# A change to a kernel

A Trainium2 kernel in raw Bass. Each change is traced through the code before it is run; then its result is given, and at the end why.

## The inputs

From the reference program:

~~~python
D_MODEL = 1024
BATCH = 1
SEQ = 512
DEPTH = 2
CHUNK = 64
RMS_EPS = 1e-6
DN_WIDTH = D_MODEL // 2
DN_DHEAD = 128
DN_HEADS = DN_WIDTH // DN_DHEAD
DN_CONV = 4
SA_WIDTH = D_MODEL // 4
SA_DHEAD = 64
SA_HEADS = SA_WIDTH // SA_DHEAD
SA_DKV = SA_DHEAD
IDX_HEADS = 4
IDX_DHEAD = 64
IDX_TOPK_MAX = 256
Q_BLOCK = 128
HG_WIDTH = D_MODEL // 4
HG_DHEAD = 64
HG_HEADS = HG_WIDTH // HG_DHEAD
D_MIX = DN_WIDTH + SA_WIDTH + HG_WIDTH
D_FF = 2816
FFN_CONV = 3
SPLIT_SIZES = (DN_WIDTH, DN_WIDTH, DN_WIDTH, DN_WIDTH, DN_HEADS, DN_HEADS,
               SA_WIDTH, SA_DKV, SA_DKV, IDX_HEADS * IDX_DHEAD, IDX_DHEAD, IDX_HEADS,
               HG_WIDTH, HG_WIDTH, HG_WIDTH, HG_WIDTH)
D_IN = sum(SPLIT_SIZES)
SPLIT_POINTS = tuple(int(p) for p in np.cumsum(SPLIT_SIZES)[:-1])
HEAD_DIM = 64
LRU_WIDTH = D_MODEL // 2
LRU_BLOCKS = LRU_WIDTH // HEAD_DIM
SB_HEADS = D_MODEL // 256
FOX_HEADS = D_MODEL // 256
SB_WIDTH = SB_HEADS * HEAD_DIM
CONV_WIDTH = 4
LRU_C = 8.0
def setup_inputs(seed=0):
    out = dict(first_inputs(seed))
    for name, value in second_inputs(seed + 1).items():
        if name != "x":
            out[name + "_2"] = value
    return out
def setup_inputs(seed=0):
    import zlib
    import numpy as np
    out = dict(_drawn_inputs(seed))
    spreads = {}
    factors = {'hg_lb': 7.337,
     'hg_norm': 2.996,
     'b_fgate_2': 34.216,
     'conv_b_2': 2.889,
     'b_rgate_2': 57.214,
     'b_igate_2': 32.888,
     'g_qk_2': 3.513}
    for name, (base, spread) in spreads.items():
        noise = np.random.default_rng([zlib.crc32(name.encode()), seed]).standard_normal(out[name].shape)
        drawn = base * np.exp(spread * noise) if base else spread * noise
        out[name] = __import__('jax').numpy.asarray(drawn.astype(out[name].dtype))
    for name, factor in factors.items():
        out[name] = (out[name] * factor).astype(out[name].dtype)
    return out
~~~

## The kernel

This version passes the check below. Parts that the changes do not touch are left out, as marked.

~~~python
from contextlib import ExitStack
import math
import numpy as np
import concourse.bass as bass
from concourse import mybir
ALU = mybir.AluOpType
ACT = mybir.ActivationFunctionType
F32 = mybir.dt.float32
FR = mybir.dt.float32r
U32 = mybir.dt.uint32
AX = mybir.AxisListType.X
ENGINES = ("pe", "act", "dve", "pool", "sp")
# ... lines 13 to 37 left out
    rows, cols = weights.shape[0], width(weights)
# ... lines 39 to 42 left out
        self.edge, self.used, self.warm, self.ahead = edge, 0.0, False, []
# ... lines 44 to 57 left out
        self.mode, self.loaded, self.moving, self.ends, self.last, self.floor = None, {}, {}, {}, 0.0, floor
# ... lines 59 to 67 left out
        mode, key, _, _ = s.tile
# ... lines 69 to 72 left out
        mode, key, rows, cols = s.tile
# ... lines 74 to 90 left out
        self.sem, self.by, self.load, self.rests, self.n = None, 0, None, False, None
    def then_inc(self, sem, n):
        if n:
            value = self.queue.program.value
            value[sem] = value.get(sem, 0) + n
            self.sem, self.by = sem, n
            return sem, value[sem]
class Queue:
    def __init__(self, program, lane, eng):
        self.program, self.eng, self.sem, self.waits = program, eng, f"{lane}_{eng}", []
    def wait_ge(self, *pairs):
        self.waits += flat(list(pairs))
    def put(self, issue, cost, tables=None):
        s = Step(self, issue, self.waits, cost, tables)
        s.section = self.program.section
        self.waits = []
        self.program.steps.append(s)
        return s
# ... lines 109 to 112 left out
    def matmul(self, out, lhsT, rhs, **kw):
        records, n, m = 1 if lhsT.dtype == FR else 2, width(rhs), width(lhsT)
        s = self.put(lambda e: e.matmul(out, lhsT, rhs, **kw), records * max(records * n, 2 * m) / 2.4)
        s.tile, s.records, s.size = tile_of(lhsT, out), records, n
        s.out, s.stop = out, kw["stop"]
        return s
    def transpose(self, out, x, ident):
        s = self.put(lambda e: e.transpose(out, x, ident), 2 * width(x) / 2.4)
        s.tile, s.records, s.size = tile_of(x, out), 1, width(ident)
        s.out, s.stop = out, True
        return s
    def activation(self, out, x, func, **kw):
        tables = (kw.pop("table"),) if "table" in kw else TABLES.get(func)
        kw = {k: v for k, v in kw.items() if v is not None}
        cost = 60 + 0.88 * width(out) + 90 * ("scale" in kw and not isinstance(kw["scale"], float))
        return self.put(lambda e: e.activation(out, x, func, **kw), cost, tables)
    def tensor_tensor(self, out, a, b, op):
        return self.vector(lambda e: e.tensor_tensor(out, a, b, op), width(out))
    def scalar_tensor_tensor(self, out, a, scalar, b, op0, op1):
        return self.vector(lambda e: e.scalar_tensor_tensor(out, a, scalar, b, op0, op1), width(out), 125.0)
    def tensor_scalar(self, out, a, s1, s2, op0, *op1):
        return self.vector(lambda e: e.tensor_scalar(out, a, s1, s2, op0, *op1), width(out), 110.0, 0.8)
    def tensor_copy(self, out, a):
        return self.vector(lambda e: e.tensor_copy(out, a), width(out), 65.0, 0.8)
# ... lines 137 to 148 left out
    def memset(self, out, value):
        return self.vector(lambda e: e.memset(out, value), width(out) / 2)
# ... lines 151 to 158 left out
        self.pe, self.act, self.dve, self.pool, self.sp = (Queue(program, name, e) for e in ENGINES)
# ... lines 160 to 171 left out
    def lane(self, name):
        if name not in self.lanes:
            self.lanes[name] = Lane(self, name)
        return self.lanes[name]
# ... lines 176 to 178 left out
        s.n, s.next = n, []
# ... lines 180 to 194 left out
    clock, ready, later = ({e: x() for e in engines} for x in (float, list, list))
# ... lines 196 to 279 left out
    seen = {}
    for s in queue:
        need = {}
        for sem, value in s.waits:
# ... lines 284 to 287 left out
        for sem, value in need.items():
# ... lines 289 to 293 left out
class Slot:
    def __init__(self, ap=None, sem=None):
        self.ap, self.sem, self.free, self.full = ap, sem, [], None
class Turn:
    def __init__(self, slots):
        self.slots, self.n = slots, 0
    def next(self):
        self.n += 1
        return self.slots[(self.n - 1) % len(self.slots)]
# ... lines 303 to 347 left out
P = 128
S = 512
# ... lines 350 to 361 left out
    at = 0
# ... lines 363 to 380 left out
    same = (r // 64) == (c // 64)
    r6, c6 = r % 64, np.arange(64)[None, :]
    a = np.zeros((128, NCONST), np.float32)
    def put(name, m, k=0):
        a[:, CONST[name] + k:CONST[name] + k + m.shape[1]] = m
# ... lines 386 to 430 left out
        self.stat = [Slot(self.place(f"stat{i}", [P, 12])) for i in range(2)]
# ... lines 432 to 446 left out
        at = self.top
# ... lines 448 to 464 left out
    def lane(self, name):
        return self.program.lane(name)
    def place(self, name, shape, dtype=F32, at=None):
        n = (4 * int(np.prod(shape[1:])) + 31) // 32 * 32
        if at is None:
            at = self.top
            self.top += n
        assert at + n <= 229344, (name, at, n)
        return self.nc.alloc_sbuf_tensor_at(name, shape, dtype, offset=at)
    def k(self, name, n=128, i=0):
        at = CONST[name] + i
        return self.con[:, at:at + n]
    def k2(self, name, n=128, i=0):
        at = CONST2[name] + i
        return self.con2[:, at:at + n]
    def p1(self, l, name, i=0, n=1):
        at = l * W1 + COL1[name] + i
        return self.small[:, at:at + n]
    def p2(self, l, name, i=0, n=1):
        at = 2 * W1 + l * W2 + COL2[name] + i
        return self.small[:, at:at + n]
def chunk(mem, src, cols, parts=None):
# ... lines 487 to 494 left out
    r.free = [w.lo_ready]
# ... lines 496 to 515 left out
def product(mem, dram, cols, xh, xl, x_ready, bank, chunks=(8,), modulate=False):
# ... lines 517 to 521 left out
        w.free = [done]
# ... lines 523 to 530 left out
        w.free = [w.done]
# ... lines 532 to 539 left out
        w.free = [w.done]
# ... lines 541 to 547 left out
        t.free = [half.free for half in t.half]
# ... lines 549 to 555 left out
        t.free = [squared]
# ... lines 557 to 564 left out
        b.done = q.pe.matmul(b.ap[:, j:j + 1], t.ap[:, P * n:P * n + P], mem.k("ones", 1), start=start and n == 0, stop=stop and j == blocks[-1]).then_inc(q.pe.sem, 1)
    t.free = [b.done]
# ... lines 567 to 575 left out
    b.free = [mean]
# ... lines 577 to 588 left out
        laid = q.pe.matmul(to.ap[:, P * j:P * j + P], r[:, j - a:j - a + 1].to_broadcast([P, P]), mem.k("ident"), start=True, stop=True).then_inc(q.pe.sem, 1)
    stat.free, to.free, to.laid = [laid], [], laid
# ... lines 591 to 598 left out
    b.free = [s.then_inc(q.pe.sem, 1)]
# ... lines 600 to 605 left out
def normed(mem, gain, shift=None, mod_ready=None):
    used = []
    for i in range(NT):
        mem.h_ready[i] = [None, None]
# ... lines 610 to 649 left out
        mem.r[h] = half_rstd(mem, h, mem.banks[5])
def start(mem):
    q, A, eps = mem.norm, mem.A, mem.eps
    mem.eps_set = []
    for n, v in enumerate((EPS, math.log(128.0 ** -0.5), 1.0)):
        mem.eps_set.append(q.pool.memset(eps[:, n:n + 1], v).then_inc(q.pool.sem, 1))
    one = q.pool.memset(mem.acc.ap[:, 0:P], 1.0).then_inc(q.pool.sem, 1)
    q.act.wait_ge(one)
    mem.spinner_set = q.act.activation(mem.spinner[:, :], mem.acc.ap[:, 0:P], ACT.Copy).then_inc(q.act.sem, 1)
    mem.acc.free = [mem.spinner_set]
    mem.spinner_set = [mem.spinner_set, q.pool.memset(mem.program.zeros[:, :].bitcast(F32), 0.0).then_inc(q.pool.sem, 1)]
    preload_ln(mem)
    w = mem.weights
    mem.x_ready = [[None, None] for _ in range(NT)]
# ... lines 664 to 672 left out
    mem.small_in = w.sp.dma_start(mem.small[:, :], A["small"]).then_inc("small_in", 16)
# ... lines 674 to 680 left out
        mem.r[h] = half_rstd(mem, h, b)
# ... lines 682 to 684 left out
    mem.con1_in = mem.weights.sp.dma_start(mem.con[:, 384:], mem.A["con"][:, 384:]).then_inc("con1_in", 16)
    q.act.wait_ge(mem.small_in, mem.h_ready[NT - 1])
    mem.c_ready = q.act.activation(mem.cact[:, :], mem.small[:, 2 * (W1 + W2):2 * (W1 + W2) + 8], ACT.Silu).then_inc(q.act.sem, 1)
# ... lines 688 to 711 left out
    mem.bounds = [[t[:, 16:18], t[:, 18:20], t[:, 20:22]], [t[:, 2:4], t[:, 4:6], t[:, 6:8]]]
    mem.bounds_ready = [rest, minus, least, first]
# ... lines 714 to 733 left out
        (g, g_ready), (v, v_ready) = sides
# ... lines 735 to 741 left out
        lo = q.dve.tensor_tensor(mem.al[:, f, :], g.ap[:, :], mem.ah[:, f, :].bitcast(F32), ALU.subtract).then_inc(q.dve.sem, 1)
        g.free, v.free = [lo], [s]
        mem.a_ready[f] = [hi, lo]
# ... lines 745 to 749 left out
        done = [first.pop(0) if first else product(mem, mem.A["up2"][l, j, f * 2 + n], P, mem.hh, mem.hl, mem.h_ready, b, modulate=True)
                for n, b in enumerate((g, u))]
        q.act.wait_ge(done[0], t.free)
        s = q.act.activation(t.ap[:, :], g.ap[:, :], ACT.Silu).then_inc(q.act.sem, 1)
        g.free = [s]
        q.dve.wait_ge(s, done[1])
        s = q.dve.tensor_tensor(t.ap[:, :], u.ap[:, :], t.ap[:, :], ALU.mult).then_inc(q.dve.sem, 1)
        u.free = [s]
# ... lines 758 to 760 left out
        lo = q.dve.tensor_tensor(mem.al[:, f, :], t.ap[:, :], mem.ah[:, f, :].bitcast(F32), ALU.subtract).then_inc(q.dve.sem, 1)
        t.free = [lo]
        mem.a_ready[f] = [hi, lo]
def down(mem, dram, xh, xl, x_ready, chunks, take, halved=1, spare=None, norm=True):
# ... lines 765 to 774 left out
        blocks, sums = (2 * h, 2 * h + 1), mem.banks[7]
# ... lines 776 to 790 left out
    def take(i, b, done, h=None):
# ... lines 792 to 798 left out
        b.free = [s]
        m_ready[i] = [s, s] if h is None else [s, None] if h == 0 else [m_ready[i][0], s]
    return take
def add_x(mem, gain, mod_ready, last=False):
    tmp = Turn(mem.tmps[:3])
    def take(i, b, done, h=None):
# ... lines 805 to 807 left out
        b.free = [s]
# ... lines 809 to 824 left out
        columns = []
# ... lines 826 to 897 left out
        w.free = [done]
def transposes(mem, q, b, blocks, wait):
    for n, x in enumerate(blocks):
        q.pe.wait_ge(wait, b.free)
        s = q.pe.transpose(b.ap[0:width(x), P * n:P * n + x.shape[0]], x, mem.k("ident")).then_inc(q.pe.sem, 1 if n == len(blocks) - 1 else 0)
    return s
# ... lines 904 to 910 left out
    lo = q.pool.tensor_tensor(t.fr[:, :], t.ap[:, :], high.ap[:, :].bitcast(F32), ALU.subtract).then_inc(q.pool.sem, 1)
    q.pe.wait_ge(hi, b.free, mem.spinner_set, mem.same64_set)
    m = q.pe.matmul(b.ap[:, :], ones[:, :], high.ap[:, :], start=True, stop=False).then_inc(q.pe.sem, 1)
    high.free = [m, lo]
# ... lines 915 to 920 left out
    b.free, t.free = [log], []
    q.act.wait_ge(log)
    return q.act.activation(t.ap[:, :], t.ap[:, :], ACT.Exp, scale=-0.5).then_inc(q.act.sem, 1)
def to_mix(mem, q, i, y, y_ready, gain, r, r_ready, t, times=None, times_ready=None):
# ... lines 925 to 933 left out
    lo = q.dve.tensor_tensor(mem.hl[:, i, :], t.ap[:, :], mem.hh[:, i, :].bitcast(F32), ALU.subtract).then_inc(q.dve.sem, 1)
    t.free = [lo]
    mem.mix_ready[i] = [hi, lo]
def run(mem):
    A = mem.A
    mem.modulation = modulation_steps(mem)
    mem.out_done = []
    start(mem)
    for l in range(DEPTH):
        mem.program.section = "first", l
        mixer1(mem, l)
        mem.program.section = None
# ... lines 946 to 950 left out
    for l in range(DEPTH):
        while mem.mod_ready[l][2] is None:
            next(mem.modulation, None)
        for j in range(3):
            ready = mem.mod_ready[l][j]
# ... lines 956 to 971 left out
def layout1(mem, at):
    def put(name, shape, dtype=F32):
        nonlocal at
        t = mem.place(name, shape, dtype, at)
        at += (4 * int(np.prod(shape[1:])) + 31) // 32 * 32
        return t
    first = at
    mem.pairs = []
    for p in range(2):
# ... lines 981 to 986 left out
        v.wk = mem.place(f"dwk{p}", [P, 2, S], F32, k_at)
        v.u0 = mem.place(f"du0{p}", [P, 2, 4, P], F32, v_at)
        v.kdec = put(f"dkd{p}", [P, 2, 4, P])
        v.qk = put(f"dqk{p}", [P, 8, 64])
        v.s = Turn([Slot(put(f"ds{p}{i}", [P, 2, P])) for i in range(2)])
        v.u = Turn([Slot(put(f"du{p}{i}", [P, 2, P])) for i in range(2)])
        if p == 0:
            mem.sz = mem.place("sz", [P, 4, S], F32, k_at)
# ... lines 995 to 1009 stand in the diff
    mem.ast = [Slot(put(f"ast{i}", [P, 8])) for i in range(6)]
    mem.hq, mem.hk, mem.hb, mem.hg = (mem.place(n, [P, 2, S], F32, 16512 + 4096 * i) for i, n in enumerate(("hq", "hk", "hb", "hg")))
    mem.hi = put("hi", [P, 4, 256])
    mem.he, mem.ht = mem.acc, Turn([mem.mod_sum, Slot(put("ht", [P, S]))])
    mem.ha, mem.hkd = Slot(put("ha", [P, 8, 64])), Slot(put("hkd", [P, 4, P]))
    mem.hs = Slot(put("hs", [P, 64, 7]))
    mem.hgl = put("hgl", [P, 2, 8])
    assert at <= 229344 - 4096, at
    mem.m_mix = mem.place("m_mix", [P, NT, S], F32, first)
def mixer1(mem, l):
    A, B, tmps = mem.A, mem.banks, mem.tmps
    before = list(mem.x_ready)
    x_free = normed(mem, lambda i: mem.p1(l, "mix_pre", i))
    parked = [None] * NT
    if l:
        for i in range(NT):
            q = mem.output
# ... lines 1027 to 1032 stand in the diff
    early = {u: (b, done) for u, b, done in zip(first, (B[0], B[1], B[7]), projections)}
    rest(mem, B[5])
    if not l:
        parameters(mem)
    def project(u):
        if u in early:
            return early[u]
        b = dense.next()
        done = product(mem, tiles[u], P, mem.hh, mem.hl, mem.h_ready, b)
        projections.append(done)
        return b, done
    def spread(x, n):
        return x.unsqueeze(2).to_broadcast([x.shape[0], x.shape[1], n])
    def rep(m, n):
        return m.unsqueeze(1).to_broadcast([m.shape[0], n, m.shape[1]])
# ... lines 1048 to 1054 stand in the diff
    def gates():
        q, t = mem.lane("gates"), tmps[0]
        b, done = project(21)
        q.dve.wait_ge(done)
        k1 = q.dve.tensor_copy(mem.ki[0:64, :], b.ap[0:64, :]).then_inc(q.dve.sem, 1)
# ... lines 1060 to 1073 stand in the diff
        q.dve.wait_ge(turned, mem.small_in)
        x = q.dve.tensor_tensor(g4["x"], bj[:, :, 8:12], dt, ALU.add).then_inc(q.dve.sem, 1)
        q.act.wait_ge(wi, x)
        s = q.act.activation(g4["beta"], bj[:, :, 4:8], ACT.Exp, scale=-1.0).then_inc(q.act.sem, 1)
# ... lines 1078 to 1081 left out
        beta = q.dve.reciprocal(G["beta"], G["beta"]).then_inc(q.dve.sem, 1)
# ... lines 1083 to 1096 left out
        lo = q.dve.tensor_tensor(G["glo"].bitcast(FR), G["g"], G["ghi"], ALU.subtract).then_inc(q.dve.sem, 1)
# ... lines 1098 to 1108 left out
        sums = q.dve.tensor_copy(mem.gs[:, 128:160], b.ap[:, 0:32]).then_inc(q.dve.sem, 1)
# ... lines 1110 to 1115 left out
        bexp = q.dve.tensor_tensor(G["bexp"], G["eG"], G["beta"], ALU.mult).then_inc(q.dve.sem, 1)
# ... lines 1117 to 1119 left out
        kdf = q.act.activation(G["kdf"], G["kdf"], ACT.Exp).then_inc(q.act.sem, 1)
# ... lines 1121 to 1151 left out
    def dn_prepare(p, d, gt):
# ... lines 1153 to 1217 left out
        for x in range(8):
            for h in range(2):
                r0 = slice(64 * h, 64 * h + 64)
# ... lines 1221 to 1223 left out
        MT = q.act.activation(bMT.ap[:, :, :], cols(b), ACT.Copy).then_inc(q.act.sem, 1)
        b.free = [MT]
        X, Z, Y = bA, bB, bC
# ... lines 1227 to 1229 left out
        xs = q.dve.tensor_tensor(X.ap[:, :, :], X.ap[:, :, :], rep(mem.k("eye", 64), 8), ALU.add).then_inc(q.dve.sem, 1)
# ... lines 1231 to 1234 left out
        zs = q.pool.tensor_tensor(Z.ap[:, :, :], Z.ap[:, :, :], rep(mem.k("eye", 64), 8), ALU.add).then_inc(q.pool.sem, 1)
        def squares(b, lhs, rhs, wait):
            for x in range(8):
                for h in range(2):
                    r0 = slice(64 * h, 64 * h + 64)
# ... lines 1240 to 1248 left out
        for n in range(5):
            w, b = 2 << n, prep.next()
            some = lambda b: b.ap[:, 0:256].rearrange("p (x c s) -> p x c s", x=8, s=w)
            mx = squares(b, bMT.ap, blocks(X, w, 0), [MT, xs])
            q.dve.wait_ge(mx, cleared)
            ys = q.dve.tensor_tensor(blocks(Y, w, 0), some(b), rep(mem.k("mb", 32, 32 * n), 8).rearrange("p x (c s) -> p x c s", s=w), ALU.mult).then_inc(q.dve.sem, 1)
            b.free = [ys]
            b2 = prep.next()
            yz = squares(b2, Y.ap, blocks(Z, w, 1), [ys, zs])
            if n < 4:
# ... lines 1259 to 1261 left out
                xs = q.dve.tensor_tensor(blocks(X, w, 0), blocks(X, w, 0), some(b), ALU.subtract).then_inc(q.dve.sem, 1)
                b.free = [xs]
                q.pool.wait_ge(yz, xy)
                cleared = q.pool.memset(blocks(Y, 2 * w, 1), 0.0).then_inc(q.pool.sem, 1)
# ... lines 1266 to 1272 stand in the diff
            b = prep.next()
            m = transposes(mem, q, b, [v.v[:, e, P * j:P * j + P] for j in range(4)], v_ready)
# ... lines 1275 to 1289 left out
            bk.append(s)
            r["kdec"].append(s2)
        r["u0"], r["wk"] = [], []
# ... lines 1293 to 1319 stand in the diff
        q, v = mem.lane(f"dn_scan{p}"), mem.pairs[p]
        state = state_ready = None
        r["o"] = []
        for n in range(8):
            h, j = n % 2, n // 2
            r0, at, u = slice(64 * h, 64 * h + 64), 64 * n, v.u.next()
            if n:
# ... lines 1327 to 1333 stand in the diff
            else:
                q.dve.wait_ge(r["u0"], u.free)
                u_ready = q.dve.tensor_copy(u.ap[r0, :, :], v.u0[r0, :, j, :]).then_inc(q.dve.sem, 1)
            new = new_ready = None
            if n < 7:
# ... lines 1339 to 1345 stand in the diff
                        g = 16 * h + 4 * j + 2 * p + e
                        q.dve.wait_ge(m, state_ready, new.free, gt["gl"])
                        new_ready.append(q.dve.scalar_tensor_tensor(new.ap[:, e, :], state.ap[:, e, :], gl[:, g:g + 1], b.ap[:, P * e:P * e + P], ALU.mult, ALU.add).then_inc(q.dve.sem, 1))
# ... lines 1349 to 1353 left out
            for e in range(2):
                o = b.ap[:, 64 * e:64 * e + 64]
                if n:
# ... lines 1357 to 1363 stand in the diff
            r["o"].append(s)
            u.free = [mo, m]
            if n:
                state.free = [mo, new_ready]
            state, state_ready = new, new_ready
# ... lines 1369 to 1377 left out
    def dn_out(rs, zd):
        q = mem.lane("dn_out")
        for r in rs:
            v = mem.pairs[r["p"]]
            for e in range(2):
# ... lines 1383 to 1402 stand in the diff
                b.free = [a]
                w = G["wi"][:, 4 * i + h:4 * i + h + 1]
                if h == 0:
                    q.dve.wait_ge(a, gt["wi"])
# ... lines 1407 to 1413 left out
        for _ in range(TOP // 8):
            for i in (3, 2, 1):
                score, st = mem.score[i][:, 0:P * (i + 1)], stat[i]
# ... lines 1417 to 1429 left out
        return s, used
    def dsa_project(free):
# ... lines 1432 to 1465 stand in the diff
            q.dve.wait_ge(s, st.free)
            s = q.dve.tensor_reduce(st.ap[:, 0:1], L.ap[:, 0:n], AX, ALU.max, negate=True).then_inc(q.dve.sem, 1)
            q.act.wait_ge(s)
            s = q.act.activation(L.ap[:, 0:n], L.ap[:, 0:n], ACT.Exp, bias=st.ap[:, 0:1], accum_out=st.ap[:, 1:2]).then_inc(q.act.sem, 1)
# ... lines 1470 to 1475 left out
        def values(i, h, L, ready):
# ... lines 1477 to 1480 left out
            q.act.wait_ge(m, pt.free)
            s = q.act.activation(pt.ap[:, 0:n], b.ap[:, 0:n], ACT.Copy).then_inc(q.act.sem, 1)
# ... lines 1483 to 1492 stand in the diff
        before = None
        for i in range(4):
            for h in range(4):
                L = logits(i, h)
                if before:
                    values(*before)
                before = (i, h, *L)
# ... lines 1500 to 1538 left out
    def hg_tile(ti, d):
# ... lines 1540 to 1542 left out
        q_ready, k_ready, b_ready, i_ready = d["q", ti], d["k", ti], d["b", ti], d["i"]
# ... lines 1544 to 1655 left out
    r0 = dn_prepare(0, d0, gt)
# ... lines 1657 to 1668 left out
    for i in range(2):
# ... lines 1670 to 1672 left out
        lo = q.dve.tensor_tensor(mem.hl[:, 4 + i, :], mem.ysa[:, i, :], mem.hh[:, 4 + i, :].bitcast(F32), ALU.subtract).then_inc(q.dve.sem, 1)
# ... lines 1674 to 1687 left out
def layout2(mem, at):
    def put(name, shape, dtype=F32):
        nonlocal at
        t = mem.place(name, shape, dtype, at)
        at += (4 * int(np.prod(shape[1:])) + 31) // 32 * 32
        return t
# ... lines 1694 to 1703 left out
    mem.lru = Turn([Slot() for i in range(2)])
    mem.spare2 = [Slot(), Slot()]
    for i, (L, w) in enumerate(zip(mem.lru.slots, mem.spare2)):
# ... lines 1707 to 1723 stand in the diff
def mixer2(mem, l, gate, mod_ready):
    A, B, tmps = mem.A, mem.banks, mem.tmps
    before = list(mem.x_ready)
# ... lines 1727 to 1732 left out
    if l == 0:
# ... lines 1734 to 1736 left out
        for out, name, n in ((mem.ntri, "ntri", P), (mem.nones, "nones", P), (mem.sel, "sel", 4)):
            q.act.wait_ge(mem.con2_in, before)
            mem.rounded.append(q.act.activation(out[:, :], mem.k2(name, n), ACT.Copy).then_inc(q.act.sem, 1))
# ... lines 1740 to 1745 stand in the diff
            q.sp.wait_ge(zero)
            w_in.append(q.sp.dma_start(w[64 * p:64 * p + 64, :, 64 * p:64 * p + 64], src[l].rearrange("(t p) i j -> p i t j", p=2)[p]).then_inc(f"gate_in{n}{p}", 16))
    t, lam = mem.lsm, mem.p2(l, "lam", 0, 4)
# ... lines 1749 to 1760 left out
    g8 = q.dve.tensor_scalar(mem.g8[:, 0:1], mem.p2(l, "g_qk", 0), 0.125, None, ALU.mult).then_inc(q.dve.sem, 1)
    def project(u, cols=P, dram=None):
        if u in early:
            return early[u]
        b = dense.next()
        done = product(mem, tiles[u] if dram is None else dram, cols, mem.hh, mem.hl, mem.h_ready, b)
        projections.append(done)
# ... lines 1768 to 1779 stand in the diff
        for t0, b, done in product_tok(mem, src, dense):
            q.act.wait_ge(done)
            s = q.act.activation(dst[:, t0:t0 + 2, :].rearrange("p a b -> p (a b)"), b.ap[:, :], ACT.Copy).then_inc(q.act.sem, 1)
            b.free = [s]
            d += [s, s]
            projections.append(done)
# ... lines 1786 to 1800 stand in the diff
        b, done = project(0, 4, A["in2f"][l])
        x, e, w, z = (mem.frow[0:4, i, :] for i in range(4))
# ... lines 1803 to 1821 left out
        columns = q.dve.tensor_copy(mem.ftm[:, :], b.ap[:, 0:16]).then_inc(q.dve.sem, 1)
        b.free = [columns]
        both = mem.both[0:64, :]
# ... lines 1825 to 1829 left out
        lo = q.dve.tensor_tensor(both[32:36, :], e, both[0:4, :].bitcast(F32), ALU.subtract).then_inc(q.dve.sem, 1)
        rows = []
        for h in range(4):
            q.pe.wait_ge(lo, mem.rounded, b.free)
            m = q.pe.matmul(b.ap[:, :], mem.sel[0:64, h:h + 1].to_broadcast([64, P]), both, start=True, stop=True).then_inc(q.pe.sem, 1)
            q.act.wait_ge(m)
            rows.append(q.act.activation(mem.nfb[:, h, :], b.ap[:, :], ACT.Copy).then_inc(q.act.sem, 1))
# ... lines 1837 to 1848 stand in the diff
            q.dve.wait_ge(s, mem.con2_in)
            s = q.dve.tensor_tensor(L.ap[:, n - P:n], L.ap[:, n - P:n], mem.k2("later"), ALU.add).then_inc(q.dve.sem, 1)
            q.dve.wait_ge(s, st.free)
# ... lines 1852 to 1860 left out
        def values(ti, hp, i, L, l_ready):
            h, lo, q, n, pt = 2 * ti + hp, 64 * hp, mem.lane(f"fox{i % 2}"), P * (i + 1), mem.fpt.next()
            m = transposes(mem, q, b, [L.ap[:, P * k:P * k + P] for k in range(i + 1)], l_ready)
            L.free = [m]
# ... lines 1865 to 1883 stand in the diff
                    L = logits(ti, hp, i)
                    if before:
# ... lines 1886 to 1906 stand in the diff
                    s = q.act.activation(t.ap[:, 0:n], t.ap[:, 0:n], ACT.Exp, scale=-1.0).then_inc(q.act.sem, 1)
                    q.act.wait_ge(s)
# ... lines 1909 to 1929 left out
                    q.pool.wait_ge(e)
                    w_ready[i] = q.pool.affine_select(out=wi[:, 0:P], in_=wi[:, 0:P], pattern=[[1, P]], compare_op=ALU.is_gt, fill=0.0, base=0, channel_multiplier=-1).then_inc(q.pool.sem, 1)
# ... lines 1932 to 1945 stand in the diff
            q, L = mem.lane(f"lru{ti % 2}"), mem.lru.next()
            b, m = project(ti)
            w = lambda k: mem.p2(l, "conv", 4 * k + ti)
# ... lines 1949 to 1973 left out
            m2 = q.dve.scalar_tensor_tensor(L.r[:, :], L.u[:, :], 1.0, L.r[:, :], ALU.add, ALU.mult).then_inc(q.dve.sem, 1)
# ... lines 1975 to 1991 left out
    columns, rows = fox_gates()
# ... lines 1993 to 2070 left out
    def put(base, table, name, m):
        k = base + table[name]
        small[:, k:k + m.shape[1]] = m
# ... lines 2074 to 2120 left out
~~~

## The check

Each version is built for the chip and then run in the instruction-level simulator with its race detector on. The run must end, and the outputs must be finite and agree with the reference within bounds. A version can fail by a data race, a semaphore race, a deadlock, NaN or inf, wrong values, a read of memory that it has not written, or a refusal by the build. The simulator fills memory that was never written with NaN and refuses most reads of bytes that still belong to an earlier tile.

## Change 1, to the kernel above

~~~diff
--- before.py
+++ after.py
@@ -995,15 +995,17 @@
         mem.pairs.append(v)
     b_at = at
     mem.bA, mem.bB, mem.bC, mem.bM, mem.bMT = (Slot(put(n, [P, 8, 64])) for n in ("bA", "bB", "bC", "bM", "bMT"))
+    mem.bZ = mem.place("bZ", [P, 8, P], F32, b_at + 2048 * 3)
     mem.bM.fr, mem.bMT.fr = (mem.place(f"b{i}r", [P, S], FR, b_at + 2048 * i) for i in (3, 4))
     mem.bV, mem.bK = Slot(put("bV", [P, 2, 4, P])), Slot(put("bK", [P, 2, 4, P]))
     mem.spare1 = [Slot(), Slot()]
     for i, w in enumerate(mem.spare1):
         w.hi, w.lo = (mem.place(f"w{n}1{i}", [P, 1024], FR, b_at + 8192 * i + 4096 * (n == "l")) for n in "hl")
+    mem.av = mem.place("av", [P, 5, 64], F32, at)
+    at += 1024
     mem.gs = put("gs", [P, 308])
-    mem.ysa = put("ysa", [P, 2, S])
-    mem.qi, mem.ki = put("qi", [P, 2, S]), put("ki", [P, S])
-    mem.av = put("av", [P, 4, 64])
+    mem.qi, mem.ki = put("qi", [P, 4, S]), put("ki", [P, S])
+    mem.ysa = mem.qi.rearrange("p (t x) s -> p t x s", x=2)[:, :, 0, :]
     mem.score = [put("b0", [P, P])] + [put(f"score{i}", [P, P * (i + 1)]) for i in range(1, 4)]
     mem.logit = [Slot(put(f"logit{i}", [P, S])) for i in range(2)]
     mem.apt = Slot(put("apt", [P, S]))
@@ -1027,6 +1029,14 @@
             q.sp.wait_ge(mem.x_ready[i])
             parked[i] = q.sp.dma_start(A["out"][:, i, :], mem.x[:, i, :]).then_inc(f"park{i}", 16)
     x_free += parked
+    mem.padded = []
+    q = mem.lane("padding")
+    q.pool.wait_ge(before)
+    mem.padded.append(q.pool.memset(mem.qi[:, :, :], 0.0).then_inc(q.pool.sem, 1))
+    for v in mem.pairs:
+        for u in v.u.slots:
+            q.pool.wait_ge(before)
+            u.free = [q.pool.memset(u.ap[:, :, :], 0.0).then_inc(q.pool.sem, 1)]
     dense = Turn(B[0:2])
     tiles, first = A["in1"][l], (21, 16, 17)
     projections = together(mem, [tiles[u] for u in first], (B[0], B[1], B[7]))
@@ -1048,7 +1058,7 @@
     def cols(b):
         return b.ap[:, :].rearrange("p (x s) -> p x s", s=64)
     G = {}
-    for n, name in enumerate(("wi", "beta", "x", "e", "w", "z", "sp", "g", "G", "GL", "eG", "bexp", "kdf", "ghi", "glo")):
+    for n, name in enumerate(("x", "e", "w", "z", "wi", "beta", "sp", "g", "G", "GL", "eG", "bexp", "kdf", "ghi", "glo")):
         G[name] = mem.gs[:, 16 * n:16 * n + 16]
     gh, gl, ea = mem.gs[:, 240:272], mem.gs[:, 272:304], mem.gs[:, 304:308]
     g4 = {n: v.rearrange("p (j h) -> p j h", j=4) for n, v in G.items()}
@@ -1060,14 +1070,12 @@
         q.dve.wait_ge(done)
         k2 = q.dve.tensor_copy(mem.ki[64:128, :], b.ap[0:64, :]).then_inc(q.dve.sem, 1)
         q.dve.wait_ge(done, t.free)
-        rows = q.dve.tensor_copy(t.ap[64:128, :], b.ap[64:128, :]).then_inc(q.dve.sem, 1)
+        rows = q.dve.tensor_copy(t.ap[:, :], b.ap[:, :]).then_inc(q.dve.sem, 1)
         b.free = [k1, k2, rows]
         b = B[2]
-        for j in range(4):
-            q.pe.wait_ge(rows, b.free)
-            turned = q.pe.transpose(b.ap[:, 64 * j:64 * j + 64], t.ap[64:128, P * j:P * j + P], mem.k("ident")[64:128, 64:128]).then_inc(q.pe.sem, 1)
+        turned = transposes(mem, q, b, [t.ap[:, P * j:P * j + P] for j in range(4)], rows)
         t.free = [turned]
-        bj = b.ap[:, 0:256].rearrange("p (j x) -> p j x", j=4)
+        bj = b.ap[:, :].rearrange("p (j x) -> p j x", j=4)[:, :, 64:128]
         dt = rep(mem.p1(l, "dt", 0, 4), 4)
         q.dve.wait_ge(turned)
         wi = q.dve.tensor_scalar(g4["wi"], bj[:, :, 0:4], 0.0625, None, ALU.mult).then_inc(q.dve.sem, 1)
@@ -1266,7 +1274,13 @@
             q.dve.wait_ge(yz, zs, xy)
             zs = q.dve.tensor_tensor(blocks(Z, w, 1), blocks(Z, w, 1), some(b2), ALU.subtract).then_inc(q.dve.sem, 1)
             b2.free = [zs]
-        bMT.free, X.free, Y.free = [mx], [mx], [yz]
+        X.free, Y.free, apart = [mx], [yz], []
+        q.pool.wait_ge(mx, bM.free)
+        blank = q.pool.memset(mem.bZ[:, :, :], 0.0).then_inc(q.pool.sem, 1)
+        for h in range(2):
+            r0 = slice(64 * h, 64 * h + 64)
+            q.act.wait_ge(zs, blank)
+            apart.append(q.act.activation(mem.bZ[r0, :, 64 * h:64 * h + 64], Z.ap[r0, :, :], ACT.Copy).then_inc(q.act.sem, 1))
         r["kdec"], bv, bk, v_turned, k_turned = [], [], [], [], []
         for e in range(2):
             h = 2 * p + e
@@ -1293,27 +1307,23 @@
         for e in range(2):
             b = prep.next()
             for j in range(4):
-                for h in range(2):
-                    r0 = slice(64 * h, 64 * h + 64)
-                    q.pe.wait_ge(zs, bv[e], b.free)
-                    m = q.pe.matmul(b.ap[r0, P * j:P * j + P], Z.ap[r0, 2 * j + e, :], bV.ap[r0, e, j, :], start=True, stop=True).then_inc(q.pe.sem, 1)
+                q.pe.wait_ge(apart, bv[e], b.free)
+                m = q.pe.matmul(b.ap[:, P * j:P * j + P], mem.bZ[:, 2 * j + e, :], bV.ap[:, e, j, :], start=True, stop=True).then_inc(q.pe.sem, 1)
             q.act.wait_ge(m, v_turned)
             s = q.act.activation(v.u0[:, e, :, :], b.ap[:, :].rearrange("p (j x) -> p j x", j=4), ACT.Copy).then_inc(q.act.sem, 1)
             b.free = [s]
             r["u0"].append(s)
-            b, m2 = prep.next(), None
-            for h in range(2):
-                r0 = slice(64 * h, 64 * h + 64)
-                other = m2
-                for j in range(4):
-                    at = P * j + 64 * h
-                    q.pe.wait_ge(zs, bk[e], other, b.free)
-                    m2 = q.pe.matmul(b.ap[:, at:at + 64], bK.ap[r0, e, j, :], Z.ap[r0, 2 * j + e, :], start=True, stop=True).then_inc(q.pe.sem, 1)
+            b = prep.next()
+            for j in range(4):
+                q.pe.wait_ge(apart, bk[e], b.free)
+                m2 = q.pe.matmul(b.ap[:, P * j:P * j + P], bK.ap[:, e, j, :], mem.bZ[:, 2 * j + e, :], start=True, stop=True).then_inc(q.pe.sem, 1)
             q.act.wait_ge(m2, k_turned, kk, qk)
             s = q.act.activation(v.wk[:, e, :], b.ap[:, :], ACT.Copy).then_inc(q.act.sem, 1)
             b.free = [s]
             r["wk"].append(s)
-        bV.free, bK.free, Z.free = [m], [m2], [m2]
+        Z.free = apart
+        bM.free = bMT.free = [m, m2]
+        bV.free, bK.free = [m], [m2]
         return r
     def dn_scan(r, gt):
         p = r["p"]
@@ -1327,7 +1337,7 @@
                 b = scan.next()
                 for e in range(2):
                     q.pe.wait_ge(state_ready, r["wk"], b.free)
-                    m = q.pe.matmul(b.ap[r0, P * e:P * e + P], v.wk[:, e, at:at + 64], state.ap[:, e, :], start=True, stop=True).then_inc(q.pe.sem, 1)
+                    m = q.pe.matmul(b.ap[:, P * e:P * e + P], v.wk[:, e, P * j:P * j + P], state.ap[:, e, :], start=True, stop=True).then_inc(q.pe.sem, 1)
                 q.dve.wait_ge(m, r["u0"], u.free)
                 u_ready = q.dve.tensor_tensor(u.ap[r0, :, :], v.u0[r0, :, j, :], b.ap[r0, 0:256].rearrange("p (e x) -> p e x", e=2), ALU.subtract).then_inc(q.dve.sem, 1)
                 b.free = [u_ready]
@@ -1339,7 +1349,7 @@
                 b, new = scan.next(), v.s.next()
                 for e in range(2):
                     q.pe.wait_ge(u_ready, r["kdec"], b.free)
-                    m = q.pe.matmul(b.ap[:, P * e:P * e + P], v.kdec[r0, e, j, :], u.ap[r0, e, :], start=True, stop=True).then_inc(q.pe.sem, 1)
+                    m = q.pe.matmul(b.ap[:, P * e:P * e + P], v.kdec[:, e, j, :], u.ap[:, e, :], start=True, stop=True).then_inc(q.pe.sem, 1)
                 if n:
                     new_ready = []
                     for e in range(2):
@@ -1357,7 +1367,7 @@
                     q.pe.wait_ge(state_ready, r["q"], b.free)
                     q.pe.matmul(o, state.ap[:, e, :], v.q[:, e, at:at + 64], start=True, stop=False).then_inc(q.pe.sem, 1)
                 q.pe.wait_ge(u_ready, r["qk"], b.free)
-                mo = q.pe.matmul(o, u.ap[r0, e, :], v.qk[r0, 2 * j + e, :], start=n == 0, stop=True).then_inc(q.pe.sem, 1)
+                mo = q.pe.matmul(o, u.ap[:, e, :], v.qk[:, 2 * j + e, :], start=n == 0, stop=True).then_inc(q.pe.sem, 1)
             q.act.wait_ge(mo, r["q"])
             s = q.act.activation(v.q[:, :, at:at + 64], b.ap[:, 0:P].rearrange("p (e x) -> p e x", e=2), ACT.Copy).then_inc(q.act.sem, 1)
             b.free = [s]
@@ -1383,20 +1393,26 @@
                 h, rt, t = 2 * r["p"] + e, prep_tmp[0], prep_tmp[1]
                 r_ready = head_rstd(mem, q, v.q[:, e, :], r["o"], mem.ones, P, prep.next(), rt)
                 to_mix(mem, q, h, v.q[:, e, :], r["o"], mem.p1(l, "dn_norm"), rt, r_ready, t, mem.sz[:, h, :], zd[h])
+    def heads(q, i, b, done, free, scale=None):
+        ready = []
+        for x in range(2):
+            rows = slice(64 * x, 64 * x + 64)
+            q.act.wait_ge(done, free)
+            ready.append(q.act.activation(mem.qi[rows, 2 * i + x, :], b.ap[rows, :], ACT.Copy, scale=scale).then_inc(q.act.sem, 1))
+        return ready
     def dsa_choose(gt):
         q, qi_ready = mem.lane("dsa_choose"), []
         for i in range(2):
             b, done = project(16 + i)
-            q.act.wait_ge(done)
-            qi_ready.append(q.act.activation(mem.qi[:, i, :], b.ap[:, :], ACT.Copy).then_inc(q.act.sem, 1))
-            b.free = [qi_ready[-1]]
+            qi_ready += heads(q, i, b, done, mem.padded)
+            b.free = qi_ready[-2:]
         s, stat, used = {}, {}, []
         for i in (3, 2, 1):
             n, score, stat[i] = P * (i + 1), mem.score[i], mem.ast[i]
             for h in range(4):
-                lo, b, t = 64 * (h % 2), dsa.next(), logit.next()
-                q.pe.wait_ge(qi_ready[h // 2], gt["ki"], b.free)
-                m = q.pe.matmul(b.ap[:, 0:n], mem.qi[lo:lo + 64, h // 2, P * i:P * i + P], mem.ki[lo:lo + 64, 0:n], start=True, stop=True).then_inc(q.pe.sem, 1)
+                b, t = dsa.next(), logit.next()
+                q.pe.wait_ge(qi_ready[h], gt["ki"], b.free)
+                m = q.pe.matmul(b.ap[:, 0:n], mem.qi[:, h, P * i:P * i + P], mem.ki[:, 0:n], start=True, stop=True).then_inc(q.pe.sem, 1)
                 used.append(m)
                 q.act.wait_ge(m, t.free)
                 a = q.act.activation(t.ap[:, 0:n], b.ap[:, 0:n], ACT.Relu).then_inc(q.act.sem, 1)
@@ -1432,34 +1448,34 @@
         q, q_ready, t = mem.lane("dsa_in"), [], tmps[2]
         for i in range(2):
             b, done = project(18 + i)
-            q.act.wait_ge(done, free)
-            q_ready.append(q.act.activation(mem.qi[:, i, :], b.ap[:, :], ACT.Copy, scale=0.125).then_inc(q.act.sem, 1))
-            b.free = [q_ready[-1]]
+            q_ready += heads(q, i, b, done, free, 0.125)
+            b.free = q_ready[-2:]
         b, done = project(20)
         q.dve.wait_ge(done, free)
         k1 = q.dve.tensor_copy(mem.ki[0:64, :], b.ap[0:64, :]).then_inc(q.dve.sem, 1)
         q.dve.wait_ge(done)
         k2 = q.dve.tensor_copy(mem.ki[64:128, :], b.ap[0:64, :]).then_inc(q.dve.sem, 1)
         q.dve.wait_ge(done, t.free)
-        rows = q.dve.tensor_copy(t.ap[64:128, :], b.ap[64:128, :]).then_inc(q.dve.sem, 1)
+        rows = q.dve.tensor_copy(t.ap[:, :], b.ap[:, :]).then_inc(q.dve.sem, 1)
         b.free = [k1, k2, rows]
         b = B[6]
-        for j in range(4):
-            q.pe.wait_ge(rows, b.free)
-            m = q.pe.transpose(b.ap[:, 64 * j:64 * j + 64], t.ap[64:128, P * j:P * j + P], mem.k("ident")[64:128, 64:128]).then_inc(q.pe.sem, 1)
+        m = transposes(mem, q, b, [t.ap[:, P * j:P * j + P] for j in range(4)], rows)
         t.free = [m]
         q.act.wait_ge(m)
-        v_ready = q.act.activation(mem.av[:, :, :], b.ap[:, 0:256].rearrange("p (j x) -> p j x", j=4), ACT.Copy).then_inc(q.act.sem, 1)
-        b.free = [v_ready]
+        v_ready = [q.act.activation(mem.av[:, 0:4, :], b.ap[:, :].rearrange("p (j x) -> p j x", j=4)[:, :, 64:128], ACT.Copy).then_inc(q.act.sem, 1)]
+        q.act.wait_ge(m, gt["g"])
+        v_ready.append(q.act.activation(mem.av[:, 4, :], b.ap[:, 64:128], ACT.Copy).then_inc(q.act.sem, 1))
+        b.free = v_ready
         return q_ready, [k1, k2], v_ready
     def dsa_attend(chosen, ready):
         q_ready, k_ready, v_ready = ready
-        done, pt, stat = [], mem.apt, Turn(mem.ast)
+        done, pt, stat, multiplied = [], mem.apt, Turn(mem.ast), {}
+        pairs = mem.av.rearrange("p k d -> p (k d)")
         def logits(i, h):
             n, q = P * (i + 1), mem.lane(f"dsa{h % 2}")
-            ti, lo, b, L, st = h // 2, 64 * (h % 2), dsa.next(), logit.next(), stat.next()
-            q.pe.wait_ge(q_ready[ti], k_ready, b.free)
-            m = q.pe.matmul(b.ap[:, 0:n], mem.qi[lo:lo + 64, ti, P * i:P * i + P], mem.ki[lo:lo + 64, 0:n], start=True, stop=True).then_inc(q.pe.sem, 1)
+            b, L, st = dsa.next(), logit.next(), stat.next()
+            q.pe.wait_ge(q_ready[h], k_ready, b.free)
+            m = multiplied[i, h] = q.pe.matmul(b.ap[:, 0:n], mem.qi[:, h, P * i:P * i + P], mem.ki[:, 0:n], start=True, stop=True).then_inc(q.pe.sem, 1)
             q.dve.wait_ge(m, chosen[i], L.free)
             s = q.dve.tensor_tensor(L.ap[:, 0:n], b.ap[:, 0:n], mem.score[i][:, 0:n], ALU.add).then_inc(q.dve.sem, 1)
             b.free = [s]
@@ -1483,10 +1499,11 @@
             b.free = [s]
             b = dsa.next()
             for k in range(i + 1):
+                at = 64 * ((k - h % 2) % 4)
                 q.pe.wait_ge(s, v_ready, b.free)
-                m = q.pe.matmul(b.ap[lo:lo + 64, 0:P], mem.av[:, k, :], pt.ap[:, P * k:P * k + P], start=k == 0, stop=k == i).then_inc(q.pe.sem, 1)
+                m = q.pe.matmul(b.ap[:, 0:P], pairs[:, at:at + P], pt.ap[:, P * k:P * k + P], start=k == 0, stop=k == i).then_inc(q.pe.sem, 1)
             pt.free = [m]
-            q.act.wait_ge(m)
+            q.act.wait_ge(m, multiplied[i, h], multiplied[i, h - h % 2])
             y = q.act.activation(mem.ysa[lo:lo + 64, ti, P * i:P * i + P], b.ap[lo:lo + 64, 0:P], ACT.Copy).then_inc(q.act.sem, 1)
             b.free = [y]
             done.append(y)
@@ -1707,17 +1724,16 @@
         w.hi, w.lo = (mem.place(f"w{n}2{i}", [P, 1024], FR, at + 4096 * (n == "l")) for n in "hl")
         L.u, L.r, L.i, L.a, L.g = (put(f"l{n}{i}", [P, S]) for n in "uriag")
     mem.ylru = put("ylru", [P, 4, S])
-    mem.sq, mem.sk = put("sbq", [P, 2, S]), put("sbk", [P, 2, S])
+    mem.sq, mem.sk = put("sbq", [P, 2, S]), put("sbk", [P, 4, S])
     mem.sv, mem.fv = put("sbv", [P, 4, 256]), put("fxv", [P, 4, 256])
     mem.ssl = mem.place("ssl", [P, 1280], FR, at)
     mem.ssp, mem.sw = Slot(put("ssp", [P, 1280])), Slot(put("sw", [P, 1280]))
     mem.ssh = put("ssh", [P, 1280], FR)
-    y_at = at
-    mem.ysb, mem.yfx = put("ysb", [P, 2, S]), put("yfx", [P, 2, S])
-    mem.frow = mem.place("frow", [P, 4, S], F32, y_at)
-    mem.both = mem.place("both", [P, S], FR, y_at + 2 * 4 * S)
-    mem.fq, mem.fk = put("fxq", [P, 2, S]), put("fxk", [P, 2, S])
+    mem.fq, mem.fk = put("fxq", [P, 4, S]), put("fxk", [P, 2, S])
+    mem.ysb, mem.yfx = (x.rearrange("p (t x) s -> p t x s", x=2)[:, :, 0, :] for x in (mem.sk, mem.fq))
     mem.nfb = put("nfb", [P, 4, S])
+    mem.frow = mem.place("frow", [P, 4, S], F32, at)
+    mem.both = mem.place("both", [P, S], FR, at + 2 * 4 * S)
     mem.fl = Turn([Slot(put(f"fl{i}", [P, S])) for i in range(3)])
     mem.fpt = Turn([Slot(put(f"fpt{i}", [P, S])) for i in range(2)])
     mem.fst = Turn([Slot(put(f"fst{i}", [P, 4])) for i in range(6)])
@@ -1740,6 +1756,10 @@
     q.pool.wait_ge(before)
     q.pool.wait_ge(before)
     zero = [q.pool.memset(mem.wr[:, :, :], 0.0).then_inc(q.pool.sem, 1), q.pool.memset(mem.wi[:, :, :], 0.0).then_inc(q.pool.sem, 1)]
+    mem.padded = []
+    for y in (mem.sk, mem.fq):
+        q.pool.wait_ge(before)
+        mem.padded.append(q.pool.memset(y[:, :, :], 0.0).then_inc(q.pool.sem, 1))
     w_in = []
     for n, (w, src) in enumerate(((mem.wr, A["rg"]), (mem.wi, A["ig"]))):
         for p in range(2):
@@ -1768,12 +1788,19 @@
         return b, done
     def sb_project():
         q, d = mem.lane("sb_in"), {}
-        for n, (dst, u) in enumerate(((mem.sq, 8), (mem.sk, 10))):
-            for i in range(2):
-                b, done = project(u + i)
-                q.act.wait_ge(done)
-                d[n, i] = q.act.activation(dst[:, i, :], b.ap[:, :], ACT.Copy, scale=0.125 if n == 0 else 1.0).then_inc(q.act.sem, 1)
-                b.free = [d[n, i]]
+        for i in range(2):
+            b, done = project(8 + i)
+            q.act.wait_ge(done)
+            d[0, i] = q.act.activation(mem.sq[:, i, :], b.ap[:, :], ACT.Copy, scale=0.125).then_inc(q.act.sem, 1)
+            b.free = [d[0, i]]
+        for i in range(2):
+            b, done = project(10 + i)
+            d[1, i] = []
+            for x in range(2):
+                rows = slice(64 * x, 64 * x + 64)
+                q.act.wait_ge(done, mem.padded)
+                d[1, i].append(q.act.activation(mem.sk[rows, 2 * i + x, :], b.ap[rows, :], ACT.Copy).then_inc(q.act.sem, 1))
+            b.free = d[1, i]
         return d
     def values(q, dst, src):
         d = []
@@ -1786,15 +1813,21 @@
         return d
     def fox_project():
         q, d, b2, tmp = mem.lane("fox_in"), {}, B[7], Turn(tmps[2:4])
-        for n, (dst, u) in enumerate(((mem.fq, 12), (mem.fk, 14))):
+        for n, u in enumerate((12, 14)):
             for i in range(2):
                 b, done = project(u + i)
                 r = tmp.next()
                 r_ready = head_rstd(mem, q, b.ap[:, :], done, mem.same64, 64, b2, r)
-                g = mem.g8[:, 0:1] if n == 0 else mem.p2(l, "g_qk", 1)
-                q.dve.wait_ge(r_ready, g8)
-                d[n, i] = q.dve.scalar_tensor_tensor(dst[:, i, :], b.ap[:, :], g, r.ap[:, :], ALU.mult, ALU.mult).then_inc(q.dve.sem, 1)
-                b.free = r.free = [d[n, i]]
+                if n:
+                    q.dve.wait_ge(r_ready)
+                    d[n, i] = [q.dve.scalar_tensor_tensor(mem.fk[:, i, :], b.ap[:, :], mem.p2(l, "g_qk", 1), r.ap[:, :], ALU.mult, ALU.mult).then_inc(q.dve.sem, 1)]
+                else:
+                    d[n, i] = []
+                    for x in range(2):
+                        rows = slice(64 * x, 64 * x + 64)
+                        q.dve.wait_ge(r_ready, g8, mem.padded)
+                        d[n, i].append(q.dve.scalar_tensor_tensor(mem.fq[rows, 2 * i + x, :], b.ap[rows, :], mem.g8[rows, 0:1], r.ap[rows, :], ALU.mult, ALU.mult).then_inc(q.dve.sem, 1))
+                b.free = r.free = d[n, i]
         return d
     def fox_gates():
         q, t = mem.lane("fox_gates"), late
@@ -1837,12 +1870,15 @@
             b.free = [rows[-1]]
         return columns, rows
     def fox_attention(ready, v_ready, columns, rows):
-        done, b, bo, sums = [], B[5], B[6], []
+        done, b, bo = [], B[5], B[6]
+        for t in mem.fl.slots + mem.fpt.slots:
+            t.free = rows
         def logits(ti, hp, i):
-            h, lo, q, n = 2 * ti + hp, 64 * hp, mem.lane(f"fox{i % 2}"), P * (i + 1)
+            h, q, n = 2 * ti + hp, mem.lane(f"fox{i % 2}"), P * (i + 1)
             L, st = mem.fl.next(), mem.fst.next()
             q.pe.wait_ge(ready[0, ti], ready[1, ti], b.free)
-            m = q.pe.matmul(b.ap[:, 0:n], mem.fq[lo:lo + 64, ti, P * i:P * i + P], mem.fk[lo:lo + 64, ti, 0:n], start=True, stop=True).then_inc(q.pe.sem, 1)
+            m = q.pe.matmul(b.ap[:, 0:n], mem.fq[:, h, P * i:P * i + P], mem.fk[:, ti, 0:n], start=True, stop=True).then_inc(q.pe.sem, 1)
+            multiplied.append(m)
             q.dve.wait_ge(m, columns, rows[h], L.free)
             s = q.dve.scalar_tensor_tensor(L.ap[:, 0:n], b.ap[:, 0:n], mem.ftm[:, 4 * i + h:4 * i + h + 1], mem.nfb[:, h, 0:n], ALU.add, ALU.add).then_inc(q.dve.sem, 1)
             b.free = [s]
@@ -1865,19 +1901,17 @@
             q.act.wait_ge(m, pt.free)
             s = q.act.activation(pt.ap[:, 0:n], b.ap[:, 0:n], ACT.Copy).then_inc(q.act.sem, 1)
             b.free = [s]
-            if not (hp or i):
-                sums[:] = [bo.free]
             for k in range(i + 1):
-                q.pe.wait_ge(s, v_ready[k], sums)
-                m = q.pe.matmul(bo.ap[lo:lo + 64, P * i:P * i + P], mem.fv[:, k, 64 * h:64 * h + 64], pt.ap[:, P * k:P * k + P], start=k == 0, stop=k == i).then_inc(q.pe.sem, 1)
+                q.pe.wait_ge(s, v_ready[k], bo.free)
+                m = q.pe.matmul(bo.ap[:, P * i:P * i + P], mem.fv[:, k, P * ti:P * ti + P], pt.ap[:, P * k:P * k + P], start=k == 0, stop=k == i).then_inc(q.pe.sem, 1)
             pt.free = [m]
             sums.append(m)
-            if hp and i == 3:
+            if i == 3:
                 q = mem.lane("fox0")
-                q.act.wait_ge(sums, columns, rows)
-                done.append(q.act.activation(mem.yfx[:, ti, :], bo.ap[:, :], ACT.Copy).then_inc(q.act.sem, 1))
+                q.act.wait_ge(sums, multiplied)
+                done.append(q.act.activation(mem.yfx[lo:lo + 64, ti, :], bo.ap[lo:lo + 64, :], ACT.Copy).then_inc(q.act.sem, 1))
                 bo.free = [done[-1]]
-        before = None
+        before, sums, multiplied = None, [], []
         for ti in range(2):
             for hp in range(2):
                 for i in range(4):
@@ -1886,21 +1920,21 @@
                         values(*before)
                     before = (ti, hp, i, *L)
         values(*before)
-        return done
+        return [done[0:2], done[2:4]]
     def sb_attention(ready, v_ready, columns, rows):
         done, banks, bo, tmp, start = [], Turn(B[2:4]), B[4], Turn(tmps[0:2]), [0, 512, 896, 1152]
         sp, w = mem.ssp, mem.sw
         for ti in range(2):
-            sums = [bo.free]
             for hp in range(2):
                 h, lo = 2 * ti + hp, 64 * hp
-                sp_ready, w_ready, used = [None] * 4, [None] * 4, []
+                sp_ready, w_ready, used, multiplied = [None] * 4, [None] * 4, [], []
                 for i in (3, 2, 1, 0):
                     q, n, a0 = mem.lane(f"sb{i % 2}"), S - P * i, start[i]
                     b, t = banks.next(), tmp.next()
                     z, spi, wi = b.ap[:, 0:n], sp.ap[:, a0:a0 + n], w.ap[:, a0:a0 + n]
                     q.pe.wait_ge(ready[0, ti], ready[1, ti], b.free)
-                    m = q.pe.matmul(z, mem.sk[lo:lo + 64, ti, P * i:P * i + P], mem.sq[lo:lo + 64, ti, P * i:S], start=True, stop=True).then_inc(q.pe.sem, 1)
+                    m = q.pe.matmul(z, mem.sk[:, h, P * i:P * i + P], mem.sq[:, ti, P * i:S], start=True, stop=True).then_inc(q.pe.sem, 1)
+                    multiplied.append(m)
                     q.act.wait_ge(m, t.free)
                     s = q.act.activation(t.ap[:, 0:n], z, ACT.Abs).then_inc(q.act.sem, 1)
                     q.act.wait_ge(s)
@@ -1932,14 +1966,13 @@
                 sp.free = used
                 for i in range(4):
                     a0, n = start[i], S - P * i
-                    q.pe.wait_ge(w_ready[i], v_ready[i], sums)
-                    m = q.pe.matmul(bo.ap[lo:lo + 64, P * i:S], mem.sv[:, i, 64 * h:64 * h + 64], w.ap[:, a0:a0 + n], start=i == 0, stop=i == 3).then_inc(q.pe.sem, 1)
+                    q.pe.wait_ge(w_ready[i], v_ready[i], bo.free)
+                    m = q.pe.matmul(bo.ap[:, P * i:S], mem.sv[:, i, P * ti:P * ti + P], w.ap[:, a0:a0 + n], start=i == 0, stop=i == 3).then_inc(q.pe.sem, 1)
                 w.free = [m]
-                sums.append(m)
-            q.act.wait_ge(sums, columns, rows)
-            done.append(q.act.activation(mem.ysb[:, ti, :], bo.ap[:, :], ACT.Copy).then_inc(q.act.sem, 1))
-            bo.free = [done[-1]]
-        return done
+                q.act.wait_ge(m, multiplied)
+                done.append(q.act.activation(mem.ysb[lo:lo + 64, ti, :], bo.ap[lo:lo + 64, :], ACT.Copy).then_inc(q.act.sem, 1))
+                bo.free = [done[-1]]
+        return [done[0:2], done[2:4]]
     def lru():
         done = []
         for ti in range(4):
~~~

### Trace

1. Hunks in order.
   - layout1: `bZ` [P,8,P] at `b_at + 6144`. `av` grows to five blocks with `at += 1024`. `qi` becomes four slots and `ysa` a view of slots 0 and 2.
   - mixer1 start: lane "padding" zeroes `qi` and the `u` slots.
   - gates: the `gs` names are reordered, and whole 128×128 transposes go into B[2].
   - dn_prepare: `bZ` is zeroed and filled, the u0 and wk matmuls run over full K, and the frees change.
   - dn_scan: full-K operands.
   - dsa: `heads`, full-K logits, paired `av` columns, and waits on `multiplied`.
   - layout2: `sk` and `fq` get four slots, `ysb` and `yfx` are views of them, and `frow` and `both` move over `fl`/`fpt`.
   - mixer2: padding memsets, split projections, full-width attention outputs, and results grouped per `ti`.

2. `bZ` bytes. bA to bMT are 2048 bytes each, so bM starts at 6144 and bMT at 8192. `bZ` is 8·128·4 = 4096 bytes, exactly bM plus bMT. Could the memset hit a live operand? It waits for `mx, bM.free`. The final `mx` (n=4) is the last printed read of `bMT.ap`. The line that sets `bM.free` within dn_prepare is left out. The old ending did not set it, so it must be set in unseen lines. Afterwards `bM.free = bMT.free = [m, m2]` holds both slots until the last `bZ` reads, for p=1 and for the spare weights.

3. `bZ` values. For h=0 rows 0–63 go to columns 0–63; for h=1 rows 64–127 go to columns 64–127. Both copies wait for `zs, blank`, and the matmuls wait for `apart`. Block-diagonal Z gives each half of u0 its own product, and gives wk columns `P*j+64*h` the rows of half h only. That equals the removed halves. Z's remaining reads are the two copies, so `Z.free = apart` is complete.

4. Scan. `v.u.next()` with two slots and eight trips: n=0 uses slot 0 and rows 0–63, n=1 slot 1 and rows 64–127, n=6 slot 0, n=7 slot 1. Each slot always receives the same half, so the other half stays zero. Is the zero ordered before the first matmul? `u.free` holds the memset, and the n=0 copy and n=1 subtract both wait for `u.free` before PE waits for `u_ready`. kdec and qk are waited for whole. The wk product now writes 128 rows of the scan bank, of which `r0` is read. Its 128-column lhsT covers exactly one j block.

5. Padding in layer 1. The `u` slots and `qi` were read in layer 0, and the memsets wait for `before`, the layer's x values, which depend on the mixer output and hence on those reads. Overwriting `u.free` loses nothing then. `q` was undefined in this body for l=0, so no later line can depend on its old value.

6. Gates. `t` now holds all 128 rows. `transposes` writes columns 128j to 128j+127, filling one 2 KiB bank, and `bj` takes 64:128 of each group, the old rows 64–127. The last transpose alone increments, and PE matmuls complete in program order. The name order moves x, e, w, z to columns 0–63 and wi, beta to 64–95. Index 8 is still G, so `mem.gs[:, 128:160]` still names G and GL.

7. `av`. The fifth block ends 256 bytes into `gs`, precisely x, e, w, z. Are these dead? The write waits for `gt["g"]`. The lines making g and filling `gt` are left out; by name these four feed g, and the later printed lines use other names, among them G, GL, eG, beta, kdf, ghi and glo. `gt` reaches `dsa_project` by closure, since the body passes it to `dn_prepare(0, d0, gt)`.

8. Paired columns. For even h: k=0 gives at=0 and rows 0–63 = v0; k=3 gives at=192, v3 then the fifth block. For odd h: k=0 gives (−1)%4=3, at=192, rows 64–127 = the fifth block, copied from `b.ap[:, 64:128]`, which is v0; k=3 gives at=128, rows 64–127 = v3. Every column read is written and `v_ready` carries both writes.

9. `ysa` on `qi`. `values(i,h)` writes slot 2ti, column block i. Its only attention reader is logits (i, 2ti). Both `multiplied[i, h]` and `multiplied[i, h - h % 2]` are waited for, and both keys exist since logits runs first. For h=1 the write lands on the zero half of slot 0, whose reader (i,0) is done. Choose-phase readers are gathered in `used`; the caller passing `free` is left out. `heads` splits rows 0–63 and 64–127, at legal start partitions, and `qi_ready[h]` indexes four entries.

10. layout2 space: sk +4096, fq +4096, ysb and yfx −8192, net zero. frow takes 8192 bytes at `at`, over fl (6144) and the first fpt (2048). `both` is at +4096, still frow's slot 2 as before. Can attention write fl early? `t.free = rows` is applied to every fl and fpt slot. The rows matmuls wait for `lo` and `b.free = [columns]`, so those reads are behind them. Whether unseen `late` aliases fl cannot be told.

11. Fox. fq holds one head per slot, and the DVE operands share their start quadrant. PE waits for both halves in `ready[0, ti]`, which waited for `mem.padded`. Dropping g8 for n=1 is covered by the earlier wait on the same in-order lane. `fv[:, k, P*ti:P*ti+P]` puts head hp on rows lo. Does anything overwrite bo before its copy? The copy at i==3 sets `bo.free`, and the next head's values wait for it. For yfx slot 2ti, `multiplied` already includes all four logits of head 2ti. It also includes the next head's first logits, which does not need this copy, so no cycle forms.

12. SB. bo is started at i=0 over 512 columns and closed at i=3. The copy waits for `m, multiplied`. The hp=1 write to the zero half of slot 2ti follows the hp=0 copy on the same sb0 act lane, which had waited for head 2ti's matmuls. The removed `columns, rows` waits protected ysb from frow, which no longer shares its bytes. The returned pairs keep one entry per ti, and nested waits pass through `flat`.

13. PSUM rules. Full-width groups on bo run one after another, so a later `start=True` clears bits only of closed groups, and the Trainium skill's PSUM page says such a clear leaves data alone. Reads of bo are separated from PE writes by `bo.free`.

14. Weighing. No certain fault appears. The riskiest access is the fifth `av` block over `gs`, closed by `q.act.wait_ge(m, gt["g"])`. Next is frow over fl, closed by `t.free = rows`. Some unseen lines (gt's keys, `late`, bM.free) leave a remainder. The forecast is that the version passes.

Verdict before the run: it passes the check (chance of passing: 82 in 100).

### Result

The version passed the check. It also gave the right result on a Trainium2 chip.

## Why change 1 passed

A near version failed with a data race:

~~~text
RaceCondition: Serialization hazard (Pool instruction with Q7 core 4 writing SBUF partitions 64-79 then Pool instruction with Q7 core 0 writing SBUF partitions 64-79): the earlier instruction is Pool instruction #12 and engine Pool is only synchronized with Pool instructions through #4 when the current instruction issues; two Q7 cores both reading, or both writing, the same 16 SBUF partitions at the same time can corrupt data and hang the Pool engine (seen on trn2 hardware). Make the Pool engine wait for the earlier instruction's completion before it issues the current one.
Earlier instruction:
[cut]
~~~

From that version to this one (the hunks that bear on the fault; 8 others are left out):

~~~diff
--- before.py
+++ after.py
@@ -1030,13 +1030,12 @@
             parked[i] = q.sp.dma_start(A["out"][:, i, :], mem.x[:, i, :]).then_inc(f"park{i}", 16)
     x_free += parked
-    mem.padded, mem.u_padded = [], []
-    for x in range(2):
-        lo, other = slice(64 * x, 64 * x + 64), slice(64 - 64 * x, 128 - 64 * x)
-        q = mem.lane("padding")
-        q.pool.wait_ge(before)
-        mem.padded.append(q.pool.memset(mem.qi[other, x::2, :], 0.0).then_inc(q.pool.sem, 1))
-        for v in mem.pairs:
+    mem.padded = []
+    q = mem.lane("padding")
+    q.pool.wait_ge(before)
+    mem.padded.append(q.pool.memset(mem.qi[:, :, :], 0.0).then_inc(q.pool.sem, 1))
+    for v in mem.pairs:
+        for u in v.u.slots:
             q.pool.wait_ge(before)
-            mem.u_padded.append(q.pool.memset(v.u.slots[x].ap[other, :, :], 0.0).then_inc(q.pool.sem, 1))
+            u.free = [q.pool.memset(u.ap[:, :, :], 0.0).then_inc(q.pool.sem, 1)]
     dense = Turn(B[0:2])
     tiles, first = A["in1"][l], (21, 16, 17)
@@ -1276,10 +1275,10 @@
             zs = q.dve.tensor_tensor(blocks(Z, w, 1), blocks(Z, w, 1), some(b2), ALU.subtract).then_inc(q.dve.sem, 1)
             b2.free = [zs]
-        bMT.free, apart = [mx], []
+        X.free, Y.free, apart = [mx], [yz], []
+        q.pool.wait_ge(mx, bM.free)
+        blank = q.pool.memset(mem.bZ[:, :, :], 0.0).then_inc(q.pool.sem, 1)
         for h in range(2):
-            r0, other = slice(64 * h, 64 * h + 64), slice(64 - 64 * h, 128 - 64 * h)
-            q.pool.wait_ge(mx, yz, xs)
-            apart.append(q.pool.memset(mem.bZ[other, :, 64 * h:64 * h + 64], 0.0).then_inc(q.pool.sem, 1))
-            q.act.wait_ge(zs, mx, yz)
+            r0 = slice(64 * h, 64 * h + 64)
+            q.act.wait_ge(zs, blank)
             apart.append(q.act.activation(mem.bZ[r0, :, 64 * h:64 * h + 64], Z.ap[r0, :, :], ACT.Copy).then_inc(q.act.sem, 1))
         r["kdec"], bv, bk, v_turned, k_turned = [], [], [], [], []
@@ -1759,9 +1758,7 @@
     zero = [q.pool.memset(mem.wr[:, :, :], 0.0).then_inc(q.pool.sem, 1), q.pool.memset(mem.wi[:, :, :], 0.0).then_inc(q.pool.sem, 1)]
     mem.padded = []
-    for x in range(2):
-        other = slice(64 - 64 * x, 128 - 64 * x)
-        for y in (mem.sk, mem.fq):
-            q.pool.wait_ge(before)
-            mem.padded.append(q.pool.memset(y[other, x::2, :], 0.0).then_inc(q.pool.sem, 1))
+    for y in (mem.sk, mem.fq):
+        q.pool.wait_ge(before)
+        mem.padded.append(q.pool.memset(y[:, :, :], 0.0).then_inc(q.pool.sem, 1))
     w_in = []
     for n, (w, src) in enumerate(((mem.wr, A["rg"]), (mem.wi, A["ig"]))):
@@ -1802,5 +1799,5 @@
             for x in range(2):
                 rows = slice(64 * x, 64 * x + 64)
-                q.act.wait_ge(done)
+                q.act.wait_ge(done, mem.padded)
                 d[1, i].append(q.act.activation(mem.sk[rows, 2 * i + x, :], b.ap[rows, :], ACT.Copy).then_inc(q.act.sem, 1))
             b.free = d[1, i]
@@ -1829,5 +1826,5 @@
                     for x in range(2):
                         rows = slice(64 * x, 64 * x + 64)
-                        q.dve.wait_ge(r_ready, g8)
+                        q.dve.wait_ge(r_ready, g8, mem.padded)
                         d[n, i].append(q.dve.scalar_tensor_tensor(mem.fq[rows, 2 * i + x, :], b.ap[rows, :], mem.g8[rows, 0:1], r.ap[rows, :], ALU.mult, ALU.mult).then_inc(q.dve.sem, 1))
                 b.free = r.free = d[n, i]
~~~

The easiest place to break was the new Pool zeroing. The message states the rule: two Q7 cores must not write the same 16 SBUF partitions unless Pool waits for the earlier instruction. Cores are counted from the operand's start partition. The near version zeroed only the unused half: with x=0, `other` is `slice(64, 128)`, so core 0 writes partitions 64-79. An earlier 128-partition Pool write from partition 0 gives those partitions to core 4. The message reports this pattern: instruction #12, with Pool synchronized only through #4. The later instruction is likely `mem.qi[other, x::2, :]`; the message is cut before naming it.

Here `q.pool.memset(mem.qi[:, :, :], 0.0)` starts at partition 0, as do the memsets of the `u` slots, `bZ`, `sk` and `fq`. Each core therefore keeps its own 16 partitions, and successive memsets need no wait between them for this hazard.

The wider memsets also cover the data halves, so writers must follow them. The fills of `qi`, `sk` and `fq` wait for `mem.padded`, the scan waits for `u.free`, and the `bZ` copies wait for `blank`.

The trace in hindsight. The forecast was right, but no step tested the Pool core map, the hazard on which the near version failed. Steps 3, 4 and 11 did close the companion risk, zeroing before data, for `bZ`, the `u` slots and `fq` (`zs, blank`, `u.free`, `mem.padded`); no step checked it for the fills of `qi` and `sk`. Step 14 calls the fifth `av` block the riskiest access; its bytes recount correctly: 1280 written, 1024 reserved, 256 over x, e, w, z. Step 2 rested on an unseen `bM.free`, step 7 on unseen lines for `g` and `gt`, step 9 on the unseen caller's `free`, and step 10 left `late` open. The pass shows no failure from any of these in the runs made.

To carry over. When a change adds Pool memsets over part of the partitions, compare each operand's start partition with the Pool instructions still in flight. If the starts differ, look for a Pool wait between them; if the memset is widened to start at 0, check that every data write follows it.
